# A change to a kernel

A Trainium2 kernel in raw Bass. Each change is traced through the code before it is run; then its result is given, and at the end why.

## The inputs

From the reference program:

~~~python
D_MODEL = 1024
BATCH = 1
SEQ = 512
DEPTH = 2
DEC_BATCH = 8
DEC_SEQ = 16
PAST_LEN = 256
CHUNK = 64
N_HEADS = 8
N_KV_HEADS = 2
HEAD_DIM = 64
GQA_GROUP = N_HEADS // N_KV_HEADS
ATT_WIDTH = N_HEADS * HEAD_DIM
KV_WIDTH = N_KV_HEADS * HEAD_DIM
IDX_HEADS = 8
IDX_DIM = 32
TOPK_MAX = 256
Q_BLOCK = 128
SGU_GROUPS = 4
SGU_CHUNK = 128
SGU_WIDTH = 512
SGU_GDIM = SGU_WIDTH // SGU_GROUPS
N_GROUPS = 4
EXP_PER_GROUP = 8
EXP_TOPK = 2
EXP_HIDDEN = 128
ROPE_THETA = 10000.0
EPS = 1e-6
IN_SPLITS = (ATT_WIDTH, KV_WIDTH, KV_WIDTH, IDX_HEADS * IDX_DIM, IDX_DIM, IDX_HEADS, SGU_WIDTH, SGU_WIDTH, D_MODEL, D_MODEL)
IN_OFFSETS = tuple(int(o) for o in np.cumsum(IN_SPLITS)[:-1])
IN_COLS = int(sum(IN_SPLITS))
kernel_name = 'hybrid_dsa_sgu_hmoe_stream_step'
_drawn_inputs = setup_inputs
def setup_inputs(seed: int = 0) -> dict:
    key = jax.random.key(seed)
    ks = jax.random.split(key, 23)
    def nrm(k, shape, scale):
        return scale * jax.random.normal(k, shape, jnp.float32)
    L, D = DEPTH, D_MODEL
    return {
        'x_prompt': nrm(ks[0], (BATCH, SEQ, D), 1.0),
        'x_sample': nrm(ks[1], (DEC_BATCH, DEC_SEQ, D), 1.0),
        'cache_k': nrm(ks[2], (L, DEC_BATCH, PAST_LEN, N_KV_HEADS, HEAD_DIM), 1.0),
        'cache_v': nrm(ks[3], (L, DEC_BATCH, PAST_LEN, N_KV_HEADS, HEAD_DIM), 1.0),
        'cache_kidx': nrm(ks[4], (L, DEC_BATCH, PAST_LEN, IDX_DIM), 1.0),
        'norm1': 1.0 + nrm(ks[5], (L, D), 0.02),
        'w_in': nrm(ks[6], (L, D, IN_COLS), D ** -0.5),
        'sgu_ln_g': 1.0 + nrm(ks[7], (L, SGU_WIDTH), 0.02),
        'sgu_ln_b': nrm(ks[8], (L, SGU_WIDTH), 0.02),
        'sgu_w': nrm(ks[9], (L, SGU_GROUPS, SGU_CHUNK, SGU_CHUNK), SGU_CHUNK ** -0.5),
        'sgu_b': 1.0 + nrm(ks[10], (L, SGU_GROUPS, SGU_CHUNK), 0.1),
        'w_pa': nrm(ks[11], (L, ATT_WIDTH, D), ATT_WIDTH ** -0.5),
        'w_pb': nrm(ks[12], (L, SGU_WIDTH, D), SGU_WIDTH ** -0.5),
        'w_out': nrm(ks[13], (L, D, D), D ** -0.5),
        'norm2': 1.0 + nrm(ks[14], (L, D), 0.02),
        'w_rg': nrm(ks[15], (L, D, N_GROUPS), D ** -0.5),
        'b_rg': nrm(ks[16], (L, N_GROUPS), 0.01),
        'w_re': nrm(ks[17], (L, D, N_GROUPS * EXP_PER_GROUP), D ** -0.5),
        'b_re': nrm(ks[18], (L, N_GROUPS * EXP_PER_GROUP), 0.01),
        'w_eg': nrm(ks[19], (L, N_GROUPS, EXP_PER_GROUP, D, EXP_HIDDEN), D ** -0.5),
        'w_eu': nrm(ks[20], (L, N_GROUPS, EXP_PER_GROUP, D, EXP_HIDDEN), D ** -0.5),
        'w_ed': nrm(ks[21], (L, N_GROUPS, EXP_PER_GROUP, EXP_HIDDEN, D), EXP_HIDDEN ** -0.5),
        'final_norm': 1.0 + nrm(ks[22], (D,), 0.02),
    }
def setup_inputs(seed=0):
    import zlib
    import numpy as np
    out = dict(_drawn_inputs(seed))
    spreads = {}
    factors = {'sgu_ln_b': 2.982, 'b_rg': 2.946, 'final_norm': 2.816}
    for name, (base, spread) in spreads.items():
        noise = np.random.default_rng([zlib.crc32(name.encode()), seed]).standard_normal(out[name].shape)
        drawn = base * np.exp(spread * noise) if base else spread * noise
        out[name] = jnp.asarray(drawn.astype(out[name].dtype))
    for name, factor in factors.items():
        out[name] = (out[name] * factor).astype(out[name].dtype)
    return out
~~~

## The kernel

This version passes the check below. Parts that the changes do not touch are left out, as marked.

~~~python
from contextlib import ExitStack
import numpy as np
import concourse.bass as bass
from concourse import mybir
F32, I32, U32 = mybir.dt.float32, mybir.dt.int32, mybir.dt.uint32
ALU = mybir.AluOpType
ACT = mybir.ActivationFunctionType
AX = mybir.AxisListType
P = 128
DEPTH, D = 2, 1024
SEQ, STREAMS, FRAMES, PAST = 512, 8, 16, 256
PT = SEQ // P
# ... lines 13 to 15 left out
HEADS, KV, HD = 8, 2, 64
GQ = HEADS // KV
# ... lines 18 to 24 left out
K0, V0, QI0, KI0, WI0 = 512, 640, 768, 1024, 1056
QKV_W = 1064
KW = (QKV_W - K0) // 2
SK0 = (0, QI0)
# ... lines 29 to 32 left out
KEYS = [P * (t + 1) for t in range(PT)] + [PAST + FRAMES]
MB_AT = [sum(KEYS[:t]) for t in range(NT)]
MB_W = sum(KEYS)
NEG = -3.3e38
SEL = -3.4e38
OFF = -1e30
SLOTS = 4
SLOT_W = KD * BLK
# ... lines 41 to 62 left out
assert AT_WIDE + 3 * COLS_T <= sum(KEYS)
NOWHERE = 1e6
(KU, IU, QU, KCU, VU, UU, VCU, SU) = range(8)
# ... lines 66 to 70 left out
UNIT_DMAS = {u: 1 for u in range(16)} | {IU: 3, KCU: 4, VCU: 2, PABU[0]: 4, PABU[1]: 4}
SLOT_OF = [u % SLOTS for u in range(12)] + [SLOTS, 0, 1, 2]
FREED_BY = {12: VCU, 13: GAU[0], 14: GBU[0], 15: PABU[0]} | {u: u - SLOTS for u in range(SLOTS, 12)}
# ... lines 74 to 78 left out
    here = [v for v in LOADED if v % PLACES == i]
    return L * len(here) + len([v for v in here if v <= e])
PER_LAYER = dict(
# ... lines 82 to 88 stand in the diff
    onehot_ready=2, table_psum=1, table_ready=1, sq1_done=5, rs1_ready=5, rs_wide_ready=1)
def prior(name, L):
    return L * PER_LAYER[name]
SG_BANK = (5, 6, 7, 2, 3)
# ... lines 93 to 108 stand in the diff
    ctx = ExitStack()
    with ctx:
        def sb(name, shape):
            return ctx.enter_context(nc.sbuf_tensor(name, shape, F32))
        def sem(name):
            return ctx.enter_context(nc.semaphore(name))
        ctx.enter_context(nc.allow_non_contiguous_dma("small parameters"))
        x = sb("x", [P, NT, D])
        xt = sb("xt", [P, KD, ROWS])
        qkv = sb("qkv", [P, NT, QKV_W])
        uv = sb("uv", [P, 2, NT, BLK])
        ring = sb("ring", [P, SLOTS, SLOT_W])
        att = sb("att", [P, GQ, ROWS])
        sgt = sb("sgt", [P, SG, ROWS])
        mb = sb("mb", [P, MB_W])
        kt = sb("kt", [P, SEQ])
        scr = sb("scr", [P, 2048])
        ident = sb("ident", [P, P])
# ... lines 127 to 133 stand in the diff
        sbias = sb("sbias", [P, 2, SG])
        corner = sb("corner", [P, SG, FRAMES])
        stat = sb("stat", [P, 150])
# ... lines 137 to 139 left out
        more = sb("more", [P, 4096])
        counted = sb("counted", [P, (ALWAYS + 2 * REST) * (EXPERTS + 1)])
# ... lines 142 to 144 left out
        mx, nmx, den, rden = (stat[:, 60 + PBUF * i:60 + PBUF * (i + 1)] for i in range(4))
# ... lines 146 to 152 left out
        kit = att[:, :, :].rearrange("p a b -> p (a b)")[:, 1024:1536]
        kis = att[:, :, :].rearrange("p a b -> p (a b)")[:, 1536:1536 + 2 * KEYS[PT]].rearrange(
            "p (s k) -> p s k", s=2)
# ... lines 156 to 162 stand in the diff
        ks_rep = [sgt_flat[:, 2048:2176], sgt_flat[:, 2176:2304]]
        def score(t):
            return mb[:, MB_AT[t]:MB_AT[t] + KEYS[t]]
# ... lines 166 to 172 stand in the diff
        sgw_flat = [ring[:, SU % SLOTS, 3072 + 512 * i:3584 + 512 * i] for i in range(2)]
        sgw_t = [sgw_flat[i].rearrange("p (g i) -> p g i", g=SG) for i in range(2)]
        def mbv(at, w):
# ... lines 176 to 210 left out
        before = scr[:, 1728:1856]
# ... lines 212 to 245 left out
        banks = [ctx.enter_context(nc.psum_tensor(f"bank{i}", [P, BLK], F32)) for i in range(8)]
        s_const = sem("s_const")
        s_ident = sem("s_ident")
        s_pool = sem("s_pool")
        s_rope = sem("s_rope")
        s_x = [sem(f"s_x{t}") for t in range(NT)]
        s_gain = sem("s_gain")
        more_gains = sem("more_gains")
        s_out = sem("s_out")
        s_fin = sem("s_fin")
        x_in = [sem(f"x_in{q}") for q in range(XBUF)]
        y_out = [sem(f"y_out{z}") for z in range(YBUF)]
        x_over, y_over = sem("x_over"), sem("y_over")
        more_up, more_down, over_rows_ready = sem("more_up"), sem("more_down"), sem("over_rows_ready")
        params, ln_loaded, wr_loaded = sem("params"), sem("ln_loaded"), sem("wr_loaded")
        kv_out, sguv_out = sem("kv_out"), sem("sguv_out")
        slot = [sem(f"slot{i}") for i in range(SLOTS + 1)]
        names = ("rden_ready u_ready ks_rep_done turned_idx unit_done rows_sent sq_done x_new rs_ready xt_psum xt_done "
                 "proj_psum proj_free rope_done rep_done kx_psum kx_done qis_done idx_psum idx_relu idx_used qk_psum "
                 "qk_done s_psum p_raw p_exp p_ready pt_psum pt_done pv_done o_psum o_done ks_psum ks_done qts_done "
# ... lines 266 to 279 stand in the diff
        up_in = [sem(f"up_in{i}") for i in range(PLACES)]
        down_in = [sem(f"down_in{i}") for i in range(PLACES)]
        xd = nc.dram_tensor("xd", (ROWS, XW), F32, kind="Internal").ap()
# ... lines 283 to 290 left out
        def key_scores(at, L):
            t = IDX_TILES[at]
            s = score(t)
            for h in range(IH):
                m = IH * at + h
                nc.vector.wait_ge(idx_relu, prior("idx_relu", L) + m + 1)
                w = qkv[:, t, WI0 + h:WI0 + h + 1]
                r = relu_b[m % 4][:, 0:KEYS[t]]
# ... lines 299 to 305 left out
        def _(sp):
# ... lines 307 to 315 left out
            sp.dma_start(x[:, PT, :], a["x_sample"].rearrange("b t d -> (b t) d")).then_inc(s_x[PT], 16)
            for L in range(DEPTH):
# ... lines 318 to 394 left out
                sp.wait_ge(rs_wide_ready, prior("rs_wide_ready", L) + 1)
# ... lines 396 to 434 left out
            sp.dma_start(o[1].rearrange("b t d -> (b t) d"), x[:, PT, :]).then_inc(s_out, 16)
            sp.wait_ge(s_out, 16 * NT)
        @block.gpsimd
        def _(pool):
            def power(dst, src, scale, ready, n, out_sem, w=NT):
                pool.wait_ge(ready, n)
                pool.tensor_scalar(dst, src, scale, EPS, ALU.mult, ALU.add).then_inc(s_pool, 1)
                pool.wait_ge(s_pool, 1)
                pool.sem_clear(s_pool)
                pool.tensor_tensor(dst, dst, half[:, 0:w], ALU.pow).then_inc(out_sem, 1)
            pool.memset(ident[:, :], 0.0)
            pool.memset(half, -0.5).then_inc(s_pool, 1)
            pool.wait_ge(s_pool, 1)
            pool.sem_clear(s_pool)
            pool.affine_select(out=ident[:, :], in_=ident[:, :], compare_op=ALU.not_equal, fill=1.0,
                               base=0, pattern=[[-1, P]], channel_multiplier=1).then_inc(s_ident, 1)
            pool.dma_start(rope_t[:, :, :], a["rope"].rearrange("t p c -> p t c")).then_inc(s_rope, 16)
# ... lines 452 to 458 stand in the diff
            pool.wait_ge(s_pool, 1)
            pool.affine_select(out=tril[:, :], in_=tril[:, :], compare_op=ALU.is_ge, fill=0.0,
                               base=0, pattern=[[-1, P]], channel_multiplier=1)
            pool.affine_select(out=own[:, :], in_=own[:, :], compare_op=ALU.is_ge, fill=0.0,
                               base=0, pattern=[[-FRAMES, STREAMS]], channel_multiplier=1).then_inc(s_pool, 1)
            pool.wait_ge(s_pool, 2)
            pool.affine_select(out=own[:, :], in_=own[:, :], compare_op=ALU.is_ge, fill=0.0,
                               base=FRAMES - 1, pattern=[[FRAMES, STREAMS]], channel_multiplier=-1).then_inc(s_pool, 1)
            pool.wait_ge(s_pool, 3)
            for b in range(STREAMS):
# ... lines 469 to 475 stand in the diff
            for L in range(DEPTH):
                for t in range(NT):
# ... lines 478 to 484 left out
                for b in range(STREAMS):
                    q = slice(FRAMES * b, FRAMES * (b + 1))
                    pool.dma_start(sbias[q, 1, :], a["sgu_b"][L][:, 0:FRAMES].rearrange("g i -> i g")).then_inc(params, 16)
                    pool.dma_start(corner[q, :, :], a["sgu_w"][L][:, 0:FRAMES, 0:FRAMES].rearrange("g i j -> i g j")).then_inc(params, 16)
                for t in range(NT):
                    pool.wait_ge(turned_idx, prior("turned_idx", L) + t + 1)
                    dst = ki_rep[:, t * P:(t + 1) * P] if t < PT else kis_rep
                    if t == PT:
                        pool.tensor_copy(qis_rep[:, :, :, :],
                                         qkv[:, t, QI0:KI0].rearrange("p (h d) -> p h d", h=IH).unsqueeze(2).broadcast_to([P, IH, 4, ID]))
                    pool.tensor_copy(dst.rearrange("p (c d) -> p c d", c=4),
                                     over(qkv[:, t, KI0:KI0 + ID], 4, 1, [P, 4, ID])).then_inc(rep_done, 1)
                for t in range(NT):
                    pool.wait_ge(rope_done, prior("rope_done", L) + t + 1)
                    for c0, w, n in ((K0, P, 0), (V0, P, 1), (KI0, ID, 2)):
# ... lines 500 to 505 left out
                        pool.dma_start(dst, qkv[:, t, c0:c0 + w]).then_inc(kv_out, 16)
                pool.wait_ge(unit_done, prior("unit_done", L) + SU - SLOTS + 1)
# ... lines 508 to 510 left out
                for g in range(KV):
                    c0 = K0 + HD * g
                    pool.tensor_copy(ks_rep[g].rearrange("p (c d) -> p c d", c=2),
                                     over(qkv[:, PT, c0:c0 + HD], 2, 1, [P, 2, HD])).then_inc(ks_rep_done, 1)
                pool.wait_ge(idx_used, prior("idx_used", L) + IH * len(IDX_TILES))
                for g in range(KV):
                    q = qkv[:, PT, 0:512].rearrange("p (j g d) -> p j g d", g=KV, j=GQ)[:, :, g, :]
                    pool.tensor_copy(q_rep[g].rearrange("p (j c d) -> p j c d", j=GQ, c=2),
                                     q.unsqueeze(2).broadcast_to([P, GQ, 2, HD])).then_inc(rep_done, 1)
# ... lines 520 to 532 left out
                pool.dma_start(o[8][L].rearrange("b t c -> (b t) c"), uv[:, 1, PT, :]).then_inc(sguv_out, 16)
# ... lines 534 to 543 left out
                pool.tensor_copy(rs_wide, rs.unsqueeze(2).broadcast_to([P, NT, XW - D])).then_inc(rs_wide_ready, 1)
# ... lines 545 to 547 left out
                def index(b, w, q):
                    if type(b) is int:
                        return table[:, w, BLOCK_AT[b]:BLOCK_AT[b] + 1]
                    pool.tensor_copy(now[w][q], table[:, w, bass.ds(b, 1)]).then_inc(s_pool, 1)
                    pool.wait_ge(s_pool, 1)
                    pool.sem_clear(s_pool)
# ... lines 554 to 566 left out
                for b in range(NB):
# ... lines 568 to 572 left out
                    if b == OVER_AT - PLACES // 2:
                        pool.wait_ge(over_rows_ready, L + 1)
                        for v in range(ALWAYS):
                            i = (2 * OVER_AT + v) % PLACES
                            for dst, w, landed_sem in ((places[i][0][:, 0:1024], "w_eg", more_up),
                                                       (places[i][0][:, 1024:2048], "w_eu", more_up),
                                                       (places[i][1], "w_ed", more_down)):
                                rows = (a[w].rearrange("l g e f d -> (l g e f) d") if w == "w_ed" else
# ... lines 581 to 594 left out
        def _(pe):
            pe.wait_ge(s_ident, 1)
            idm = ident[:, :]
# ... lines 598 to 614 left out
            for L in range(DEPTH):
# ... lines 616 to 682 left out
                pe.transpose(banks[0][:, 0:P], kis_rep, idm).then_inc(kx_psum, 1)
# ... lines 684 to 717 left out
                pe.wait_ge(rope_done, prior("rope_done", L) + PT)
# ... lines 719 to 726 left out
                pe.wait_ge(qk_done, prior("qk_done", L) + 1 + GQ)
                def stream_keys(g, step):
# ... lines 729 to 735 left out
                    else:
                        pe.wait_ge(ks_rep_done, prior("ks_rep_done", L) + g + 1)
                        pe.wait_ge(ks_done, prior("ks_done", L) + g + 1)
                        mm = pe.transpose(banks[g][:, 0:P], ks_rep[g], idm)
                    mm.then_inc(ks_psum, 1)
                def stream_queries(g):
                    pe.wait_ge(rep_done, prior("rep_done", L) + NT + 1 + g)
                    pe.wait_ge(ks_done, prior("ks_done", L) + 3 + g)
                    for j in range(GQ):
                        mm = pe.transpose(banks[2 + g][:, j * P:(j + 1) * P], q_rep[g][:, j * P:(j + 1) * P], idm)
                    mm.then_inc(ks_psum, 1)
# ... lines 747 to 752 left out
                for g in range(KV):
                    stream_keys(g, 2)
                for g in range(KV):
# ... lines 756 to 758 left out
                for m in range(2):
                    pe.wait_ge(swm_ready, prior("swm_ready", L) + m + 1)
                    pe.wait_ge(ks_done, prior("ks_done", L) + 5 + m)
                    src = unit(SU)[:, 1024 * m:1024 * m + 512]
                    for g in range(SG):
                        mm = pe.transpose(banks[m][:, g * P:(g + 1) * P], src[:, g * P:(g + 1) * P], idm)
                    mm.then_inc(sw_psum, 1)
                proj_job(3 * NT + 4)
                pe.wait_ge(proj_free, prior("proj_free", L) + DENSE_JOBS - 1)
                pe.wait_ge(sw_done, prior("sw_done", L) + 2)
                def logits(p):
# ... lines 770 to 775 stand in the diff
                        if t < PT:
# ... lines 777 to 785 stand in the diff
                        pe.wait_ge(qts_done, prior("qts_done", L) + 2)
                    for n in (2 * p, 2 * p + 1):
                        t, j, g = ATT_UNITS[n]
# ... lines 789 to 803 stand in the diff
                            for h in range(KV):
                                r = slice(HD * h, HD * h + HD)
                                mm = pe.matmul(banks[4][r, j * P:(j + 1) * P], qkv[:, c, V0 + HD * h:V0 + HD * h + HD],
# ... lines 807 to 824 stand in the diff
                logits(0)
                logits(1)
                for p in range(NAP):
                    if p + 2 < NAP:
                        logits(p + 2)
# ... lines 830 to 836 stand in the diff
                def gating(t):
                    pe.wait_ge(ln_done, prior("ln_done", L) + 2 * NT + t + 1)
                    for g in range(SG):
                        mm = pe.matmul(banks[SG_BANK[t]][:, g * P:(g + 1) * P], sgw_t[t // PT][:, g, :],
                                       uv[:, 1, t, g * P:(g + 1) * P], start=True, stop=True)
                    mm.then_inc(sg_psum, 1)
                def gated_across(t):
                    pe.wait_ge(sg_used, prior("sg_used", L) + t + 1)
                    for g in range(SG):
                        mm = pe.transpose(banks[SG_BANK[t]][:, g * P:(g + 1) * P], uv[:, 0, t, g * P:(g + 1) * P], idm)
                    mm.then_inc(sgt_psum, 1)
                for n in range(2 * NT):
# ... lines 849 to 863 left out
                    if n == 0:
# ... lines 865 to 867 left out
                        pe.wait_ge(o_done, prior("o_done", L) + NT)
# ... lines 869 to 947 left out
                def hidden_across(z):
                    pe.transpose(banks[7][:, 0:P], hidden[z], idm).then_inc(ht_psum[L], 1)
# ... lines 950 to 1017 left out
        def _(act):
# ... lines 1019 to 1025 left out
            for L in range(DEPTH):
# ... lines 1027 to 1048 left out
                act.activation(kis[:, :, 0:PAST], banks[0][:, :].rearrange("p (s k) -> p s k", s=2), ACT.Copy).then_inc(kx_done, 1)
                proj_out(2 * NT)
                for i, dst in enumerate((kit, qit[:, 0, :], qit[:, 1, :])):
                    act.wait_ge(kx_psum, prior("kx_psum", L) + i + 2)
                    act.activation(dst, banks[1 + i][:, :], ACT.Copy).then_inc(kx_done, 1)
# ... lines 1054 to 1060 left out
                for at, t in enumerate(IDX_TILES):
                    if at >= 2:
                        proj_out(2 * NT + at)
                    for h in range(IH):
# ... lines 1065 to 1068 left out
                        act.activation(relu_b[m % 4][:, 0:KEYS[t]], banks[m % 4][:, 0:KEYS[t]], ACT.Relu).then_inc(idx_relu, 1)
                proj_out(2 * NT + 4)
                for i, dst in enumerate([kt[:, :]] + [qt[:, j, :] for j in range(GQ)]):
                    act.wait_ge(qk_psum, prior("qk_psum", L) + i + 1)
                    act.activation(dst, banks[i][:, :], ACT.Copy).then_inc(qk_done, 1)
                proj_out(3 * NT)
                def stream_keys(g, step):
                    act.wait_ge(ks_psum, prior("ks_psum", L) + (2 * g + step + 1 if step < 2 else 5 + g))
# ... lines 1077 to 1086 left out
                    ins.then_inc(ks_done, 1)
# ... lines 1088 to 1096 left out
                for m in range(2):
                    act.wait_ge(sw_psum, prior("sw_psum", L) + m + 1)
                    act.activation(sgw_flat[m], banks[m][:, :], ACT.Copy).then_inc(sw_done, 1)
                proj_out(3 * NT + 4)
                def exps(n):
                    t, k = ATT_UNITS[n][0], n % PBUF
                    act.wait_ge(p_raw, prior("p_raw", L) + n // 2 + 1)
                    act.activation(probs[k][:, 0:KEYS[t]], probs[k][:, 0:KEYS[t]], ACT.Exp,
                                   bias=nmx[:, k:k + 1], scale=ATT_SCALE, accum_out=den[:, k:k + 1]).then_inc(p_exp, 1)
                def normalise(n):
                    t, k = ATT_UNITS[n][0], n % PBUF
                    act.wait_ge(rden_ready, prior("rden_ready", L) + n // 2 + 1)
                    act.activation(probs[k][:, 0:KEYS[t]], probs[k][:, 0:KEYS[t]], ACT.Copy,
                                   scale=rden[:, k:k + 1]).then_inc(p_ready, 1)
                def probs_out(n):
# ... lines 1112 to 1119 stand in the diff
                    act.activation(att[:, :, t * P:(t + 1) * P],
                                   banks[4][:, :].rearrange("p (j q) -> p j q", j=GQ), ACT.Copy).then_inc(o_done, 1)
                exps(0)
                exps(1)
                for p in range(NAP):
                    if p - 1 in FILL_AT and FILL_AT[p - 1][2] == KD:
                        proj_out(FILL_AT[p - 1][0])
                    if p >= 2 and TILE_OF[p - 2] != TILE_OF[p - 1]:
                        tile_out(TILE_OF[p - 2])
# ... lines 1129 to 1142 left out
                for t in range(NT):
                    act.wait_ge(sgt_psum, prior("sgt_psum", L) + t + 1)
                    act.activation(sgt[:, :, t * P:(t + 1) * P],
                                   banks[SG_BANK[t]][:, :].rearrange("p (g q) -> p g q", g=SG), ACT.Copy).then_inc(sgt_done, 1)
                for n in range(2 * NT):
# ... lines 1148 to 1150 left out
                    for m in range(2):
                        c0 = 1024 * (n % 2) + 512 * m
                        ins = act.activation(scr[:, c0:c0 + 512], banks[4 * (n % 2) + m][:, :], ACT.Sigmoid,
                                             scale=rs1[:, n % NT:n % NT + 1])
                    ins.then_inc(mg_sig, 1)
                for n in range(2 * NT):
                    t, hf = divmod(n, 2)
                    act.wait_ge(mt_psum, prior("mt_psum", L) + n + 1)
                    act.activation(xt[:, 4 * hf:4 * hf + 4, t * P:(t + 1) * P],
                                   banks[n % 4][:, :].rearrange("p (k q) -> p k q", k=4), ACT.Copy).then_inc(mt_done, 1)
# ... lines 1161 to 1168 left out
                def silu(b, q, z):
                    act.wait_ge(gu_psum[L], b + 1)
                    act.activation(hidden[z], banks[2 + z][:, 0:P], ACT.Silu, scale=xin[q][:, D:D + 1]).then_inc(silu_done[L], 1)
                def across_out(b, z):
                    act.wait_ge(ht_psum[L], b + 1)
                    act.activation(hidden_t[z], banks[7][:, 0:P], ACT.Copy).then_inc(ht_ready[L], 1)
# ... lines 1175 to 1201 left out
        def _(dve):
            V = nc.vector
            count, last = [0], {}
            def then(ins):
                count[0] += 1
                ins.then_inc(dve_chain, 1)
                dve.wait_ge(dve_chain, count[0])
# ... lines 1209 to 1238 left out
            def step(t, make, *args, **kwargs):
                dve.wait_ge(dve_chain, last[t])
                make(*args, **kwargs).then_inc(dve_chain, 1)
# ... lines 1242 to 1256 left out
            def tile_route(t, L):
                dve.wait_ge(r_psum, prior("r_psum", L) + t + 1)
                dve.wait_ge(rs_ready, prior("rs_ready", L) + t + 1)
                raw, lg, root = banks[4][:, 36 * t:36 * t + 36], logit[:, t, :], rs[:, t:t + 1]
# ... lines 1261 to 1278 left out
                if t == NT - 1:
                    ins.then_inc(chosen_ready, 1)
                    dve.wait_ge(chosen_ready, prior("chosen_ready", L) + 1)
                    V.nop().then_inc(r_sub, 2)
# ... lines 1283 to 1291 left out
            def dispatch(L):
# ... lines 1293 to 1317 left out
                def place_hots(k):
                    V.tensor_tensor(place_hot[:, NT * k:NT * k + NT, :], over(ids[:, 0:UNITS], NT, 1, units),
                                    pair_at[:, 1, k, :].unsqueeze(2).broadcast_to(units), ALU.is_equal).then_inc(onehot_ready, 1)
# ... lines 1321 to 1336 left out
                V.nop().then_inc(table_ready, 1)
# ... lines 1338 to 1345 left out
                then(V.tensor_reduce(begun_count, begun, AX.X, ALU.add))
                then(V.tensor_scalar(over_expert, begun_count, -1.0, None, ALU.add))
                V.nop().then_inc(experts_known, 1)
                few = [P, ALWAYS, EXPERTS]
                then(V.tensor_tensor(over_hot, over(start[:, 0:EXPERTS], ALWAYS, 1, few),
                                     ids[:, 0:ALWAYS].unsqueeze(2).broadcast_to(few), ALU.is_le))
                V.tensor_scalar(over_none, ids[:, 0:ALWAYS], start[:, EXPERTS:EXPERTS + 1], NOWHERE, ALU.is_ge, ALU.mult)
                then(V.tensor_reduce(over_begun, over_hot, AX.X, ALU.add))
                then(V.scalar_tensor_tensor(over_begun, over_begun, float(P), over_none, ALU.mult, ALU.add))
                V.tensor_scalar(over_rows, over_begun, ids[:, BR:BR + 1], float(P * (EXPERTS * L - 1) - 1),
                                ALU.add, ALU.add).then_inc(over_rows_ready, 1)
                gates(L)
                then(V.tensor_tensor(part, mine, gate.unsqueeze(1).broadcast_to(each), ALU.mult))
                then(V.tensor_reduce(pair_at[:, 2, :, :], part, AX.X, ALU.add))
            dve.wait_ge(s_gain, 16)
            for L in range(DEPTH):
                for t in range(NT if L == 0 else 0):
                    rows_transposed(0, t, L)
# ... lines 1364 to 1369 stand in the diff
                    V.tensor_scalar(qkv[:, t, WI0:QKV_W], qkv[:, t, WI0:QKV_W], IH ** -0.5, None,
                                    ALU.mult).then_inc(turned_idx, 1)
                V.memset(score(0)[:, :], 0.0).then_inc(dve_chain, 1)
                count[0] += 1
                dve.wait_ge(dve_chain, count[0])
                then(V.memset(score(0)[0:64, 64:P], OFF))
                dve.wait_ge(turned_idx, prior("turned_idx", L) + NT)
                def turn_rows(t):
                    dve.wait_ge(proj_free, prior("proj_free", L) + 2 * NT + t + 1)
                    rotate(t, 0, HEADS + KV, HD, rope_t[:, t, 0:HD])
                    V.nop().then_inc(rope_done, 1)
# ... lines 1381 to 1405 left out
                def ln_step(i):
# ... lines 1407 to 1413 left out
                    if i == 2 * NT - 1:
                        V.nop().then_inc(ln_stat, 1)
                def masked_logits(p):
                    t, k = TILE_OF[p], 2 * p % PBUF
                    if p and TILE_OF[p - 1] != t:
                        dve.wait_ge(dve_chain, last[t])
                    for h in range(2):
                        n = 2 * p + h
# ... lines 1422 to 1429 stand in the diff
                            count[0] += 1
                    then(ins)
                    V.tensor_scalar(nmx[:, k:k + 2], mx[:, k:k + 2], -ATT_SCALE, None, ALU.mult).then_inc(p_raw, 1)
                def roots(p):
                    t, k = TILE_OF[p], 2 * p % PBUF
                    dve.wait_ge(p_exp, prior("p_exp", L) + 2 * p + 2)
                    ins = V.reciprocal(rden[:, k:k + 2], den[:, k:k + 2])
# ... lines 1437 to 1446 stand in the diff
                select(1, -2)
# ... lines 1448 to 1455 stand in the diff
                sw = ring[:, SU % SLOTS, :]
                w4 = sw[:, 0:512].rearrange("p (g j) -> p g j", g=SG)
                low = over(tril[:, :], SG, 1, [P, SG, P])
                V.tensor_tensor(w4, w4, low, ALU.mult).then_inc(swm_ready, 1)
                ws = sw[:, 1024:1536].rearrange("p (g b j) -> p g b j", g=SG, b=STREAMS)
                for g in range(SG):
                    ins = V.tensor_tensor(ws[:, g, :, :], over(corner[:, g, :], STREAMS, 1, [P, STREAMS, FRAMES]),
                                          own[:, :].unsqueeze(2).broadcast_to([P, STREAMS, FRAMES]), ALU.mult)
# ... lines 1464 to 1468 left out
                for p in range(NAP):
                    roots(p)
                    if p + 1 < NAP:
# ... lines 1472 to 1477 stand in the diff
                    dve.wait_ge(u_ready, prior("u_ready", L) + t + 1)
                    dve.wait_ge(sg_psum, prior("sg_psum", L) + t + 1)
                    for g in range(SG):
                        u = uv[:, 0, t, g * P:(g + 1) * P]
                        ins = V.scalar_tensor_tensor(u, banks[SG_BANK[t]][:, g * P:(g + 1) * P],
                                                     sbias[:, t // PT, g:g + 1], u, ALU.add, ALU.mult)
                    ins.then_inc(sg_used, 1)
                for n in range(2 * NT):
# ... lines 1486 to 1495 left out
                    V.tensor_tensor(uv[:, c, t, :], t1, t2, ALU.add).then_inc(mg_done, 1)
                dve.wait_ge(more_gains, 48)
                def residual(n):
# ... lines 1499 to 1501 left out
                    V.tensor_tensor(xs, xs, banks[5 + n % 3][:, :], ALU.add).then_inc(xo_done, 1)
# ... lines 1503 to 1596 left out
~~~

## The check

Each version is built for the chip and then run in the instruction-level simulator with its race detector on. The run must end, and the outputs must be finite and agree with the reference within bounds. A version can fail by a data race, a semaphore race, a deadlock, NaN or inf, wrong values, a read of memory that it has not written, or a refusal by the build. The simulator fills memory that was never written with NaN and refuses most reads of bytes that still belong to an earlier tile.

## Change 1, to the kernel above

~~~diff
--- before.py
+++ after.py
@@ -82,7 +82,7 @@
     rden_ready=20, u_ready=5, ks_rep_done=2, turned_idx=5, unit_done=16, rows_sent=1, sq_done=5, x_new=5,
     rs_ready=5, xt_psum=20, xt_done=20, proj_psum=25, proj_free=25, rope_done=5, rep_done=7, kx_psum=7, kx_done=5,
     qis_done=2, idx_psum=32, idx_relu=32, idx_used=32, qk_psum=5, qk_done=5, s_psum=40, p_raw=20, p_exp=40,
-    p_ready=40, pt_psum=40, pt_done=40, pv_done=18, o_psum=5, o_done=5, ks_psum=8, ks_done=6, qts_done=2,
+    p_ready=40, pt_psum=40, pt_done=40, pv_done=20, stream_scores=1, o_psum=5, o_done=5, ks_psum=8, ks_done=6, qts_done=2,
     ln_stat=1, ln_rs=1, ln_done=15, swm_ready=2, sw_psum=2, sw_done=2, sg_psum=5, sg_used=5, sgt_psum=5,
     sgt_done=5, mg_gate=10, mg_proj=10, mg_sig=10, mg_done=10, mt_psum=10, mt_done=10, xo_psum=10, xo_done=10,
     r_psum=5, r_exp=2, r_sub=2, xd_out=96, chosen_ready=1, count_psum=2, need_ready=1, start_psum=1, experts_known=1,
@@ -93,16 +93,14 @@
 PBUF = 4
 LBANK = (0, 1, 5, 6)
 PROMPT_UNITS = [(t, j, g) for t in range(PT) for j in range(GQ) for g in range(KV)]
-STREAM_UNITS = [(PT, j, g) for g in range(KV) for j in range(GQ)]
+STREAM_UNITS = [(PT, s, g) for s in range(4) for g in range(KV)]
 ATT_UNITS = PROMPT_UNITS + STREAM_UNITS
 NPU, NAU = len(PROMPT_UNITS), len(ATT_UNITS)
 NPP, NAP = NPU // 2, NAU // 2
 TILE_OF = [ATT_UNITS[2 * p][0] for p in range(NAP)]
 FILL_AT = {3 * i + h: (DENSE_JOBS + i, 3 * h, min(3 * h + 3, KD)) for i in range(NT) for h in range(3)}
 assert max(FILL_AT) < NPP
-ROUNDS = {1: (-2, [16]), 2: (-1, [12, 2, 2]), 3: (2, [2] * 8), PT: (10, [1, 2, 2, 2, 2])}
-def with_values(p):
-    return p < NPP or (p - NPP) % 2 == 1
+ROUNDS = {1: (-2, [16]), 2: (-1, [12, 2, 2]), 3: (2, [2] * 8), PT: (8, [1, 1, 2, 2, 2, 1])}
 def over(ap, n, axis, shape):
     return ap.unsqueeze(axis).broadcast_to(shape)
 def build(nc, a, o):
@@ -127,7 +125,10 @@
         tril = sb("tril", [P, P])
         rope_t = sb("rope_t", [P, NT, HD + ID])
         quad = sb("quad", [P, 2, P])
-        pair = sb("pair", [P, 4, P])
+        rows_of = sb("rows_of", [P, 4, P])
+        own_half = sb("own_half", [P, 2, FRAMES])
+        own_two = sb("own_two", [P, 2])
+        zero = sb("zero", [P, 1])
         own = sb("own", [P, STREAMS])
         gain = sb("gain", [P, DEPTH, 2, KD])
         rbias = sb("rbias", [P, NG + EXPERTS])
@@ -156,7 +157,7 @@
         sgt_flat = sgt[:, :, :].rearrange("p a b -> p (a b)")
         qis = sgt_flat[:, 0:2048].rearrange("p (s h q) -> p s h q", s=2, h=IH)
         qt = sgt_flat[:, 0:2048].rearrange("p (j r) -> p j r", j=GQ)
-        qts = [more[:, 2048 * g:2048 * g + 2048].rearrange("p (s j q) -> p s j q", s=4, j=GQ) for g in range(KV)]
+        qts = [more[:, 2048 * g:2048 * g + 512].rearrange("p (s r) -> p s r", s=4) for g in range(KV)]
         ki_rep = kt[:, :]
         qis_rep = more[:, 2048:3072].rearrange("p (h c d) -> p h c d", h=IH, c=4)
         kis_rep = more[:, 3072:3200]
@@ -166,7 +167,6 @@
         q_rep = [scr[:, 512 * g:512 * g + 512] for g in range(KV)]
         probs = [scr[:, 512 * i:512 * i + 512] for i in range(PBUF)]
         probs_t = [ring[:, VCU % SLOTS, 2048 + 512 * i:2560 + 512 * i] for i in range(PBUF)]
-        probs_t4 = ring[:, VCU % SLOTS, 2048:2048 + 512 * PBUF].rearrange("p (j c) -> p j c", j=PBUF)
         relu_b = [scr[:, 512 * i:512 * i + 512] for i in range(4)]
         ln_g, ln_b = (ring[:, SU % SLOTS, 2048 + 512 * i:2560 + 512 * i] for i in range(2))
         junk = [scr[:, 0:1024], scr[:, 1024:2048]]
@@ -266,14 +266,14 @@
                  "ln_stat ln_rs ln_done swm_ready sw_psum sw_done sg_psum sg_used sgt_psum sgt_done mg_gate mg_proj "
                  "mg_sig mg_done mt_psum mt_done xo_psum xo_done r_psum r_exp r_sub xd_out chosen_ready count_psum need_ready start_psum "
                  "experts_known onehot_ready table_psum table_ready over_sent dve_chain sq1_done rs1_ready "
-                 "rs_wide_ready").split()
+                 "rs_wide_ready stream_scores").split()
         (rden_ready, u_ready, ks_rep_done, turned_idx, unit_done, rows_sent, sq_done, x_new, rs_ready, xt_psum,
          xt_done, proj_psum, proj_free, rope_done, rep_done, kx_psum, kx_done, qis_done, idx_psum, idx_relu, idx_used,
          qk_psum, qk_done, s_psum, p_raw, p_exp, p_ready, pt_psum, pt_done, pv_done, o_psum, o_done, ks_psum, ks_done,
          qts_done, ln_stat, ln_rs, ln_done, swm_ready, sw_psum, sw_done, sg_psum, sg_used, sgt_psum, sgt_done, mg_gate,
          mg_proj, mg_sig, mg_done, mt_psum, mt_done, xo_psum, xo_done, r_psum, r_exp, r_sub, xd_out, chosen_ready,
          count_psum, need_ready, start_psum, experts_known, onehot_ready, table_psum, table_ready, over_sent, dve_chain, sq1_done, rs1_ready,
-         rs_wide_ready) = [sem(n) for n in names]
+         rs_wide_ready, stream_scores) = [sem(n) for n in names]
         (xin_psum, xin_ready, gu_psum, silu_done, h_done, ht_psum, ht_ready, y_psum, y_ready, over_w) = [[sem(f"{n}{l}") for l in range(DEPTH)] for n in (
             "xin_psum xin_ready gu_psum silu_done h_done ht_psum ht_ready y_psum y_ready over_w").split()]
         combine_in = [[sem(f"combine_in{t}_{k}") for k in range(2)] for t in range(NT)]
@@ -452,7 +452,8 @@
             pool.dma_start(yd[0:P, 0:HD + ID], a["rope"][0]).then_inc(y_over, 16)
             pool.memset(tril[:, :], 1.0)
             pool.memset(quad[:, :, :], 0.0)
-            pool.memset(pair[:, :, :], 0.0)
+            pool.memset(own_half[:, :, :], 0.0)
+            pool.memset(zero[:, :], 0.0)
             pool.memset(own[:, :], 1.0)
             pool.memset(over_sum, 0.0)
             pool.memset(mb[:, 0:P], 0.0).then_inc(s_pool, 1)
@@ -469,7 +470,12 @@
                 q = slice(FRAMES * b, FRAMES * (b + 1))
                 pool.memset(quad[32 * (b % 4):32 * (b % 4) + 32, b // 4, q], 1.0).then_inc(s_pool, 1)
                 pool.wait_ge(s_pool, 4 + 2 * b)
-                pool.memset(pair[64 * (b % 2):64 * (b % 2) + 64, b // 2, q], 1.0).then_inc(s_pool, 1)
+                pool.wait_ge(s_ident, 1)
+                if b < 4:
+                    pool.tensor_copy(rows_of[:, b, :].rearrange("p (j x) -> p j x", j=GQ),
+                                     over(ident[:, 32 * b:32 * b + 32], GQ, 1, [P, GQ, 32])).then_inc(s_pool, 1)
+                else:
+                    pool.memset(own_half[64 * (b % 2):64 * (b % 2) + 64, b % 2, :], 1.0).then_inc(s_pool, 1)
                 pool.wait_ge(s_pool, 5 + 2 * b)
             pool.sem_inc(s_const, 1)
             pool.sem_clear(s_pool)
@@ -770,6 +776,8 @@
                     t = TILE_OF[p]
                     if p >= 2:
                         pe.wait_ge(p_raw, prior("p_raw", L) + p - 1)
+                    if p == NPP:
+                        pe.wait_ge(stream_scores, prior("stream_scores", L) + 1)
                     for n in (2 * p, 2 * p + 1):
                         t, j, g = ATT_UNITS[n]
                         out = banks[LBANK[n % 4]][:, 0:KEYS[t]]
@@ -777,9 +785,8 @@
                             r = slice(HD * g, HD * g + HD)
                             mm = pe.matmul(out, qt[r, j, t * P:(t + 1) * P], kt[r, 0:KEYS[t]], start=True, stop=True)
                         else:
-                            for s in range(4):
-                                mm = pe.matmul(out, qts[g][:, s, j, :], qkv[:, s, SK0[g]:SK0[g] + KEYS[t]],
-                                               start=(s == 0), stop=(s == 3))
+                            pe.matmul(out, qts[g][:, j, :], qkv[:, j, SK0[g]:SK0[g] + KEYS[t]], start=True, stop=False)
+                            mm = pe.matmul(out, rows_of[:, j, :], score(PT), start=False, stop=True)
                         mm.then_inc(s_psum, 1)
                 def probs_transposes(p):
                     if p == 0:
@@ -789,15 +796,17 @@
                         pe.wait_ge(p_ready, prior("p_ready", L) + n + 1)
                         if n >= 2:
                             pe.wait_ge(pt_done, prior("pt_done", L) + n - 1)
-                        blocks = range(t + 1) if t < PT else (0, 1, 3)
-                        for i, c in enumerate(blocks):
-                            mm = pe.transpose(banks[2 + n % 2][:, i * P:(i + 1) * P],
+                        for c in range(t + 1 if t < PT else 2):
+                            mm = pe.transpose(banks[2 + n % 2][:, c * P:(c + 1) * P],
                                               probs[n % PBUF][:, c * P:(c + 1) * P], idm)
+                        if t == PT:
+                            mm = pe.matmul(banks[2 + n % 2][32 * j:32 * j + 32, 2 * P:3 * P],
+                                           probs[n % PBUF][:, 3 * P:3 * P + 32], idm, start=True, stop=True)
                         mm.then_inc(pt_psum, 1)
                 def values(p):
                     t, j, g = ATT_UNITS[2 * p]
                     pe.wait_ge(pt_done, prior("pt_done", L) + 2 * p + 2)
-                    if p and TILE_OF[p - 1] != t or p == NPP + 1:
+                    if p and TILE_OF[p - 1] != t:
                         pe.wait_ge(o_done, prior("o_done", L) + t)
                     if t < PT:
                         for c in range(t + 1):
@@ -807,18 +816,26 @@
                                                probs_t[(2 * p + h) % PBUF][:, c * P:(c + 1) * P],
                                                start=(c == 0), stop=(c == t))
                     else:
-                        r = slice(HD * g, HD * g + HD)
-                        if g == 0:
+                        if p == NPP:
                             wait_unit(VCU)
                         vc = unit(VCU)[:, 0:2048].rearrange("p (b t c) -> p b t c", b=STREAMS, t=2)
-                        o4 = banks[4][r, :].rearrange("p (j q) -> p j q", j=GQ)
-                        pe.matmul(o4, qkv[:, PT, V0 + HD * g:V0 + HD * g + HD], probs_t4[:, :, 2 * P:3 * P], start=True, stop=False)
-                        for b in range(STREAMS):
-                            for h in range(2):
-                                q0 = FRAMES * b
-                                mm = pe.matmul(o4[:, :, q0:q0 + FRAMES], vc[:, b, h, r],
-                                               probs_t4[:, :, h * P + q0:h * P + q0 + FRAMES], start=False,
-                                               stop=(b == STREAMS - 1 and h == 1))
+                        rows = slice(32 * j, 32 * j + 32)
+                        for h in range(KV):
+                            r = slice(HD * h, HD * h + HD)
+                            o4 = banks[4][r, :].rearrange("p (j q) -> p j q", j=GQ)
+                            pe.matmul(o4[:, :, rows], qkv[rows, PT, V0 + HD * h:V0 + HD * h + HD],
+                                      probs_t[(2 * p + h) % PBUF][rows, 2 * P:3 * P].rearrange("p (j x) -> p j x", j=GQ),
+                                      start=True, stop=False)
+                        for c in range(2):
+                            for half_ in range(2):
+                                for h in range(KV):
+                                    r = slice(HD * h, HD * h + HD)
+                                    o4 = banks[4][r, :].rearrange("p (j q) -> p j q", j=GQ)
+                                    q0 = 32 * j + FRAMES * c
+                                    past = probs_t[(2 * p + h) % PBUF][:, half_ * P:(half_ + 1) * P].rearrange(
+                                        "p (j c i) -> p j c i", j=GQ, c=2)
+                                    mm = pe.matmul(o4[:, :, q0:q0 + FRAMES], vc[:, 2 * j + c, half_, r], past[:, :, c, :],
+                                                   start=False, stop=(c == 1 and half_ == 1))
                     mm.then_inc(pv_done, 1)
                     if p == NAP - 1 or TILE_OF[p + 1] != t:
                         pe.drain().then_inc(o_psum, 1)
@@ -830,7 +847,7 @@
                     probs_transposes(p)
                     if p in FILL_AT:
                         fill(p)
-                    if p >= 1 and with_values(p - 1):
+                    if p >= 1:
                         values(p - 1)
                 values(NAP - 1)
                 pe.drain().then_inc(unit_done, 1)
@@ -1112,8 +1129,11 @@
                     t = ATT_UNITS[n][0]
                     act.wait_ge(pt_psum, prior("pt_psum", L) + n + 1)
                     if n >= PBUF:
-                        act.wait_ge(pv_done, prior("pv_done", L) + (n // 2 - 1 if n // 2 <= NPP + 1 else NPP + 1))
-                    w = KEYS[t] if t < PT else 3 * P
+                        act.wait_ge(pv_done, prior("pv_done", L) + n // 2 - 1)
+                    w = KEYS[t] if t < PT else 2 * P
+                    if t == PT:
+                        rows = slice(32 * ATT_UNITS[n][1], 32 * ATT_UNITS[n][1] + 32)
+                        act.activation(probs_t[n % PBUF][rows, 2 * P:3 * P], banks[2 + n % 2][rows, 2 * P:3 * P], ACT.Copy)
                     act.activation(probs_t[n % PBUF][:, 0:w], banks[2 + n % 2][:, 0:w], ACT.Copy).then_inc(pt_done, 1)
                 def tile_out(t):
                     act.wait_ge(o_psum, prior("o_psum", L) + t + 1)
@@ -1364,6 +1384,7 @@
                 if L == 0:
                     dve.wait_ge(s_rope, 16)
                     dve.wait_ge(s_const, 1)
+                    then(V.tensor_reduce(own_two[:, :], own[:, :].rearrange("p (s c) -> p c s", c=2), AX.X, ALU.add))
                 for t in range(NT):
                     dve.wait_ge(proj_free, prior("proj_free", L) + NT + t + 1)
                     rotate(t, QI0, IH + 1, ID, rope_t[:, t, HD:HD + ID])
@@ -1422,8 +1443,10 @@
                         dve.wait_ge(s_psum, prior("s_psum", L) + n + 1)
                         if n >= PBUF:
                             dve.wait_ge(pt_psum, prior("pt_psum", L) + n - PBUF + 1)
-                        ins = V.tensor_tensor_reduce(out=probs[k + h][:, 0:KEYS[t]], in0=banks[LBANK[n % 4]][:, 0:KEYS[t]],
-                                                     in1=score(t), scale=1.0, scalar=NEG, op0=ALU.add, op1=ALU.max,
+                        raw = banks[LBANK[n % 4]][:, 0:KEYS[t]]
+                        ins = V.tensor_tensor_reduce(out=probs[k + h][:, 0:KEYS[t]], in0=raw,
+                                                     in1=score(t) if t < PT else zero[:, :].broadcast_to([P, KEYS[PT]]),
+                                                     scale=1.0, scalar=NEG, op0=ALU.add, op1=ALU.max,
                                                      accum_out=mx[:, k + h:k + h + 1])
                         if h == 0:
                             ins.then_inc(dve_chain, 1)
@@ -1437,10 +1460,11 @@
                     if t == PT:
                         then(ins)
                         for h in range(2):
-                            ins = V.scalar_tensor_tensor(probs[k + h][:, 3 * P:4 * P].rearrange("p (b i) -> p b i", b=STREAMS),
-                                                         over(probs[k + h][:, PAST:PAST + FRAMES], STREAMS, 1, [P, STREAMS, FRAMES]),
+                            two = [P, 2, FRAMES]
+                            ins = V.scalar_tensor_tensor(probs[k + h][:, 3 * P:3 * P + 32].rearrange("p (b i) -> p b i", b=2),
+                                                         over(probs[k + h][:, PAST:PAST + FRAMES], 2, 1, two),
                                                          rden[:, k + h:k + h + 1],
-                                                         own[:, :].unsqueeze(2).broadcast_to([P, STREAMS, FRAMES]),
+                                                         own_two[:, :].unsqueeze(2).broadcast_to(two),
                                                          ALU.mult, ALU.mult)
                     ins.then_inc(rden_ready, 1)
                 turn_rows(PT)
@@ -1448,8 +1472,9 @@
                 for g in range(KV):
                     dve.wait_ge(ks_psum, prior("ks_psum", L) + 7 + g)
                     for s in range(4):
-                        ins = V.tensor_tensor(qts[g][:, s, :, :], banks[2 + g][:, :].rearrange("p (j q) -> p j q", j=GQ),
-                                              over(pair[:, s, :], GQ, 1, [P, GQ, P]), ALU.mult)
+                        ins = V.tensor_tensor(qts[g][:, s, :].rearrange("p (j x) -> p j x", j=GQ),
+                                              banks[2 + g][:, :].rearrange("p (j q) -> p j q", j=GQ)[:, :, 32 * s:32 * s + 32],
+                                              over(own_half[:, :, :].rearrange("p c i -> p (c i)"), GQ, 1, [P, GQ, 32]), ALU.mult)
                     ins.then_inc(qts_done, 1)
                 dve.wait_ge(params, 16 * 19 * L + 16 * 19)
                 dve.wait_ge(slot[SLOT_OF[SU]], landed(SU, L))
@@ -1472,6 +1497,9 @@
                         masked_logits(p + 1)
                     for t in (2, 3, PT):
                         select(t, p)
+                    if p == ROUNDS[PT][0] + len(ROUNDS[PT][1]) - 1:
+                        dve.wait_ge(dve_chain, last[PT])
+                        V.nop().then_inc(stream_scores, 1)
                     if p < 2 * NT:
                         ln_step(p)
                 for t in range(NT):
~~~

### Trace

1. Hunks in order.
- PER_LAYER: `pv_done` goes 18 to 20, and `stream_scores=1` is new.
- STREAM_UNITS becomes (PT, s, g). ROUNDS[PT] becomes (8, [1,1,2,2,2,1]). `with_values` goes.
- SBUF: `pair` goes; `rows_of`, `own_half`, `own_two` and `zero` arrive.
- `qts[g]` shrinks to 4 x 128 columns, and `probs_t4` goes. One semaphore is added.
- Pool: zeroing and filling of the new constants.
- PE `logits`: a wait, and two matmuls per stream unit in banks 0, 1, 5, 6.
- PE `probs_transposes`: two blocks plus one 32-row matmul in bank 2 or 3. PE `values`: one pair per stream pair, bank 4.
- ACT `probs_out`: new wait value and an extra copy.
- DVE: `own_two`, a zero operand, the 32-column spread, the `qts` build, and the `stream_scores` increment.

2. Constants on Pool. Before the loop `s_pool` is 3. At b=0 the quad memset makes it 4, the copy into `rows_of[:, 0]` makes it 5, and the wait is `5 + 2 * b` = 5. At b=3 the values are 10 and 11. At b=4 the memset takes partitions 0-63, index 0. At b=7 it takes 64-127, index 1, and the wait is 19. b=6 and 7 repeat b=4 and 5 with the same value. `s_ident` is waited before ident is read; Pool incremented it earlier, so no cycle. The zeroing of `own_half` and `zero` precedes the mb memset whose increment is waited at 1. Does that wait cover the other memsets across Q7 cores? Each core serves its own 16 partitions in queue order, and the overlapping writes use the same partition owners. `s_const` follows all of it, and DVE waits for it.

3. Who orders `rows_of` before PE? PE waits `stream_scores`, posted by DVE, which waited `s_const` in layer 0. The chain closes. `zero`, `own_half` and `own_two` are read by DVE only. `then(V.tensor_reduce(own_two...` waits for its own completion.

4. Query layout. Old `pair` had ones at partitions 64*(b%2) for s=b//2, rows 16b. New column x of pair s is row 32s+x, so its stream is 2s + x//16. `own_half[p, c, i]` is 1 where p//64 = c. So `qts[g][:, s, (j x)]` holds the masked query of head j. The source slice of bank 2+g is [128, 4, 32], and the broadcast is [128, 4, 32]. One matmul against `qkv[:, j, SK0[g]:...]` with j=s suffices, since the old sum over s had zeros for all other pairs.

5. Score addition. `rows_of[p, s, (j x)] = ident[p, 32s+x]`, so output row (j, x) receives score row 32s+x. M=128, N=272, which is one bank. The first matmul has start=True over all 272 columns and the second start=False, so it adds. Could 0 times a mask give NaN? Old code added the same score tile directly in fp32. The named sentinels -1e30, -3.3e38 and -3.4e38 are finite, and the initial tile uses OFF. The final value written by select is in omitted lines.

6. Timing of the scores. Rounds run at p = 8..13, sum 1+1+2+2+2+1 = 9; the old sum 1+2+2+2+2 is also 9. The nop is at p = 8+6-1 = 13, after `select(PT, 13)` and a wait for `last[PT]`, so the sequencer nop does not run ahead of the select. PE waits in `logits(16)`, called at PE trip 14. DVE at p=13 needs pair 14's scores, issued at PE trip 12, and exps of pair 13. Neither needs PE trip 14, so no deadlock. Layer 1 waits for 2, and each layer posts one.

7. Overlap of rounds. Tile 3 occupies p = 2..9 and PT now starts at 8; before, it started at 10. Could the two share scratch inside select? Its body is left out. `step` keeps `last[t]` per tile, and each call issues its rounds before the next call on the same DVE queue. The scores are separate ranges of mb: 768 for tile 3, 1280 for PT. A fault is not shown, though it stays open.

8. Write after read on score(PT). PE now reads it up to `logits(19)`. Its last matmul carries `s_psum`, and DVE waits for that before reading bank LBANK. Every later writer ordered after DVE's old read is therefore ordered after PE's read too.

9. Masked logits and roots. in0 is PSUM and in1 is SBUF, a stride-0 [P, 272] view of `zero`: one PSUM tensor input. Row m = 32j+16c+i has m//16 odd exactly when c=1, and `own_two[m, c]` sums own over streams of that parity, so it selects c. The spread writes columns 384..415, apart from the 272 keys. `rden_ready` comes last, and ACT normalises only 0:272 afterwards.

10. Turning the probabilities. Transposes fill columns 0:256 of bank 2+n%2. The matmul has lhsT [128, 32] and rhs ident, so output partition 32j+y, column 256+x holds probs[x, 384+y]. Output starts are 0, 32, 64, 96, all legal column tiles by the Trainium skill's TensorE page. start=True clears bits, not the transposed data. ACT copies the rows slice, then 0:256, and increments `pt_done` on the second; ACT is strict FIFO, so the first copy precedes it. All 128x256 and the 32x128 block were written, so no unwritten bytes are read.

11. Values. Unit 2p+h has g=h. For p=16, j=0; for p=19, j=3. K=32 operands both start at partition 32j: `qkv[rows, PT, ...]` and `probs_t[...][rows, 2P:3P]`. Outputs are [64, 4, 32] in bank 4. Does start=True at p=17 spoil p=16's sums? It clears bits over the bank in those quadrants, but by the PSUM page data stays and nothing adds to columns of pair 0 again. Within one p, h=0 and h=1 take different quadrants, and both starts precede the adds. The past matmuls write columns 32j+16c..+16 for streams 2j+c, rhs [128, 4, 16]. Sums and stream indices match. The K=32 write is followed by K=128 writes using all rows, not another 32-row tile; both h share row tile j.

12. Counts. `pv_done` is incremented once per p, 20 in all. Unit n reuses buffer n-4, read by values(n//2-2), so `n // 2 - 1` is exact: n=32 waits 15, n=39 waits 18. ACT's pair p needs values(p-2), issued at PE trip p-1. At p=16 `o_done` is waited for t=4; ACT's tile_out(3) sits at its trip 17, needing values(15) from PE trip 16. PE trip 17 then runs values(16). No cycle.

13. Space. `rows_of` equals `pair` at 2048 bytes. Additions are 128+8+4 = 140 bytes per partition before padding. Printed tensors already come near 208 KiB, but `counted` and other tensors depend on omitted constants, so the total cannot be formed. One more semaphore also depends on omitted counts.

14. Weighing. Layouts, counts, clears and orders all close. The riskiest new access is PE's read of score(PT), closed by `pe.wait_ge(stream_scores, ...)` behind the wait for `last[PT]`. Remaining doubts are the overlapping rounds inside select and the small SBUF growth, neither shown to fail. The forecast is a pass.

Verdict before the run: it passes the check (chance of passing: 80 in 100).

### Result

The version failed with a data race.

~~~text
PsumBankConflict: PSUM bank conflict (core 0): PE WRITE(bank4) and the earlier PE WRITE(bank4) both use PSUM bank 4, partitions 0-31, and nothing orders them: the earlier instruction is PE instruction #580 and engine PE is only synchronized with PE instructions through #579. PSUM collision: two Tensor Engine matmuls from different row tiles (stationary operands at SBUF partitions 0 and 32, tiling mode 32x64) write the same PSUM bank quadrant (partitions 0-63 and 0-63) without ordering. The PE array runs different row tiles of one tiling mode concurrently; on trn2 this is NRT error 1004 (PSUM_COLLISION) at 4 or more fp32 columns per matmul and silently wrong sums at 1-2 columns.
Prior Instruction I-2248 :  PE Matmult wait:S[slot2]>=48 out=[dt.float32@bank4_set:[[512, 64], [128, 4], [1, 32]]] in=[dt.float32@ring_set+10496:[[16384, 32], [1, 128]], dt.float32@qkv_set+4896:[[5320, 32], [1, 64]]] start_tensor_calc=True stop_tensor_calc=False tile_size=(32, 64) tile_position=(0, 0) 
Current Instruction I-2269 :  PE Matmult wait:S[pt_done]>=36 out=[dt.float32@bank4_set+32:[[512, 64], [128, 4], [1, 32]]] in=[dt.float32@ring_set+535808:[[16384, 32], [1, 128]], dt.float32@qkv_set+175136:[[5320, 32], [1, 64]]] start_tensor_calc=True stop_tensor_calc=False tile_size=(32, 64) tile_position=(32, 0) 
~~~

## Trying a fix

The message names two PE writes to bank 4, partitions 0-63, from row tiles 0 and 32. The earlier, with `slot2`, is the `start=True` own-frame matmul of `values(16)`, j=0; the current, with `pt_done` at 36 = 2*17+2, is that of `values(17)`, j=1. The new `rows = slice(32 * j, 32 * j + 32)` makes each K=32. Step 11 looked for a second row tile only within one p; the full-row matmuls between are no completion wait. PE is known complete only through #579, and the earlier write is #580. A repair must order successive pairs, also 17 to 18 and 18 to 19, for both h. `pv_done` sits on each pair's last matmul, after both own-frame matmuls, so waiting for p increments before pair p suffices. The 32-row probability matmuls contract all 128 rows and need nothing.

~~~diff
--- before.py
+++ after.py
@@ -817,4 +817,5 @@
                                                start=(c == 0), stop=(c == t))
                     else:
+                        pe.wait_ge(pv_done, prior("pv_done", L) + p)
                         if p == NPP:
                             wait_unit(VCU)
~~~

Before `values(p)` PE has posted exactly p increments of `pv_done` in the layer, so the wait can always be met and passes only after the previous pair's last matmul. Matmuls complete in program order, so both 32-row writes are then done. No count, buffer or semaphore is added. The remaining risk is a fault hidden behind this one, in layer 1 or in the values, such as the overlapping rounds inside `select`. A pass is likely. Chance of passing: 83 in 100.

The patched version passed the check.

The run confirms that ordering successive stream pairs removes the collision in the simulator; the patched version was not run on a chip. The patch cures the fault and keeps the whole change. It gives up overlap between one pair's tail and the next pair; at p=16 the wait is redundant after `o_done`. "A repair must order successive pairs" is too strong: matmuls kept in one row tile would also do.

## Why change 1 failed

The deciding rule is in the message and in the Trainium skill's PSUM page: different row tiles of one tiling mode must not write one bank and quadrant unsynchronised. Before the change `qkv[:, PT, ...]` contracted all 128 rows, so there was one row tile. The page measures real collisions, but eight K=128 matmuls of `values(16)` stand between these two writes. Whether they protect a chip is not settled.

The trace in hindsight. Step 11 went wrong. It says "The K=32 write is followed by K=128 writes using all rows, not another 32-row tile; both h share row tile j", although the same step had set j=0 for p=16 and j=3 for p=19. It took the intervening full-row matmuls as ordering without support. The wait at p=17, `pt_done`, could have been followed back to transposes issued before `values(16)`; the patched version adds the missing wait. Step 14 repeats the error when it says that "orders all close".

Step 2 reached a sound close through a false reason. For the `own_half` memsets starting at partition 64, the cores are counted from 64, so the owners differ from those of the full memset. What orders them is the later memset's increment waited at `s_pool` 1: every core has then finished its earlier work.

To carry over. When a change makes a matmul's contraction slice start at 32·j, list the row tile, bank and quadrant of every such write across loop trips, and require a wait or an explicit drain that proves the earlier row tile's write complete before another row tile of the same tiling mode writes that bank and quadrant.
